# A change to a kernel

A Trainium2 kernel in Tile. Each change is traced through the code before it is run; then its result is given, and at the end why.

## The inputs

From the reference program:

~~~python
D_MODEL = 1024
BATCH = 1
SEQ = 512
DEPTH = 2
CHUNK = 64
Q_BLOCK = 128
PLE_DIM = 256
MIX_WIDTH = D_MODEL // 2
POOL_WINDOWS = (2, 4, 8, 16)
POOL_GROUPS = len(POOL_WINDOWS)
POOL_GROUP_DIM = MIX_WIDTH // POOL_GROUPS
CONV_WIDTH = 3
ATTN_HEADS = 4
ATTN_HEAD_DIM = MIX_WIDTH // (2 * ATTN_HEADS)
ATTN_V_DIM = 2 * ATTN_HEAD_DIM
ATTN_QK_WIDTH = ATTN_HEADS * 2 * ATTN_HEAD_DIM
ATTN_V_WIDTH = ATTN_HEADS * ATTN_V_DIM
N_BRANCHES = 3
D_IN = 4 * MIX_WIDTH + 2 * ATTN_QK_WIDTH + ATTN_V_WIDTH + N_BRANCHES * D_MODEL
D_FF = 4 * D_MODEL
EPS = 1e-6
NEG_INF = -1e30
DEPTH_2 = 1
ROPE_THETA = 500000.0
NEG = -1e30
MLA_HEADS = 8
MLA_NOPE = 64
MLA_ROPE = 32
MLA_QK = MLA_NOPE + MLA_ROPE
MLA_V = 64
MLA_Q_LORA = 768
MLA_KV_LORA = 256
NSA_HEADS = 8
NSA_KV_GROUPS = 2
NSA_REP = NSA_HEADS // NSA_KV_GROUPS
NSA_HEAD = 64
NSA_ROT = NSA_HEAD // 4
CMP_LEN = 32
CMP_STRIDE = 16
CMP_HIDDEN = 256
SEL_LEN = 64
SEL_TOP = 8
SEL_Q_BLOCK = 64
WINDOW = 256
N_NSA_BRANCH = 3
N_BRANCH = 2
def setup_inputs(seed=0):
    out = dict(first_inputs(seed))
    for name, value in second_inputs(seed + 1).items():
        if name != "x":
            out[name + "_2"] = value
    return out
def setup_inputs(seed=0):
    import zlib
    import numpy as np
    out = dict(_drawn_inputs(seed))
    spreads = {}
    factors = {'lam_q1': 6.374,
     'lam_q2': 4.282,
     'norm_ple_g': 3.674,
     'ada_b_2': 7.103,
     'norm1_gain_2': 8.0,
     'mla_q_a_gain_2': 8.0,
     'mla_w_q_b_2': 7.754,
     'mla_kv_a_gain_2': 22.473,
     'mla_q_gain_2': 8.0,
     'mla_k_gain_2': 8.0,
     'nsa_q_gain_2': 8.0,
     'nsa_kc_gain_2': 8.0,
     'nsa_ks_gain_2': 35.486,
     'nsa_kw_gain_2': 30.709,
     'cmp_pos_k_2': 8.0,
     'cmp_w1_k_2': 8.0,
     'cmp_w2_k_2': 8.0,
     'cmp_pos_v_2': 8.0,
     'cmp_w1_v_2': 4.433,
     'cmp_w2_v_2': 3.607,
     'norm2_gain_2': 8.0}
    for name, (base, spread) in spreads.items():
        noise = np.random.default_rng([zlib.crc32(name.encode()), seed]).standard_normal(out[name].shape)
        drawn = base * np.exp(spread * noise) if base else spread * noise
        out[name] = __import__('jax').numpy.asarray(drawn.astype(out[name].dtype))
    for name, factor in factors.items():
        out[name] = (out[name] * factor).astype(out[name].dtype)
    return out
~~~

## The kernel

This version passes the check below. Parts that the changes do not touch are left out, as marked.

~~~python
import math
from contextlib import ExitStack
import concourse.bass as bass
import concourse.tile as tile
from concourse import mybir
from concourse._compat import with_exitstack
F32 = mybir.dt.float32
F32R = mybir.dt.float32r
I32 = mybir.dt.int32
AF = mybir.ActivationFunctionType
ALU = mybir.AluOpType
AX = mybir.AxisListType
PSUM = bass.MemoryType.PSUM
EPS = 1e-6
NEG = -1e30
T = 512
NT = 4
KD = 8
UC = 1024
C1 = [("g_mix", 8), ("g_mlp", 8), ("g_ple", 8), ("pool_s", 4), ("conv", 12), ("qg", 1), ("kg", 1), ("sub", 1)]
C2 = [("n1", 8), ("n2", 8), ("qa", 6), ("kva", 2), ("mq", 1), ("mk", 1), ("nq", 1), ("ks", 1), ("kw", 1), ("ada_b", 48)]
ROWS = [("mq_r", 32), ("mk_r", 32), ("ga", 96), ("gb", 96), ("kc_r", 64), ("pos_k", 32), ("pos_v", 32)]
CONST = [("ident", 128), ("causal", 128), ("window", 128), ("chunk", 128), ("cmpm", 128), ("rowok", 1), ("cnt", 16), ("sel", 256), ("inv", 24)]
def _offsets(spec, base=0):
    out = {}
    for n, w in spec:
        out[n] = (base, w)
        base += w
    return out, base
@with_exitstack
def model_kernel(ctx: ExitStack, tc: tile.TileContext, d: dict, out: bass.AP):
    nc = tc.nc
    pe, act, dve, pool, sp = nc.tensor, nc.scalar, nc.vector, nc.gpsimd, nc.sync
    cp = ctx.enter_context(tc.tile_pool(name="cp", bufs=1))
    qp = ctx.enter_context(tc.tile_pool(name="qp", bufs=2))
    wp = ctx.enter_context(tc.tile_pool(name="wp", bufs=2))
    tp = ctx.enter_context(tc.tile_pool(name="tp", bufs=2))
    sm = ctx.enter_context(tc.tile_pool(name="sm", bufs=4))
    dram = ctx.enter_context(tc.tile_pool(name="dram", bufs=1, space=bass.MemoryType.DRAM))
    ps = ctx.enter_context(tc.tile_pool(name="ps", bufs=2, space=PSUM))
    QB = {"u": 4, "qk": 4, "v": 2, "yc": 2, "yab": 2, "m": 2}
    def quad(tag, dt=F32R, name=None):
        return qp.tile([128, 4, T], dt, tag=tag, bufs=QB[tag], name=name or f"q_{tag}")
    def tmp(w=528, name="tmp"):
        return tp.tile([128, 528], F32, tag="tmp", bufs=5, name=name)
    def small(w, name="s"):
        return sm.tile([128, w], F32, tag=f"s{w}", bufs=6, name=f"{name}{w}")
    def acc(name="acc"):
        return ps.tile([128, T], F32, tag="acc", bufs=3, name=name)
    def psT(name="T"):
        return ps.tile([128, T], F32, tag="T", bufs=2, name=name)
    def psS(name="S"):
        return ps.tile([128, T], F32, tag="S", bufs=2, name=name)
    def psP(name="P"):
        return ps.tile([128, T], F32, tag="P", bufs=1, name=name)
    def f(ap):
        return ap.bitcast(F32)
    co, ncst = _offsets(CONST)
    cst = cp.tile([128, ncst], F32, name="cst")
    sp.dma_start(cst, d["cst"])
    def C(n):
        return cst[:, co[n][0] : co[n][0] + co[n][1]]
    c1o, n1 = _offsets(C1)
    c2o, n2 = _offsets(C2)
    cols = cp.tile([128, 2 * n1 + n2], F32, name="cols")
    sp.dma_start(cols, d["cols"])
    def col(layer, n, j=0, w=1):
        if layer < 2:
            b = layer * n1 + c1o[n][0] + j
        else:
            b = 2 * n1 + c2o[n][0] + j
        return cols[:, b : b + w]
    ro, nrow = _offsets(ROWS)
    rows = cp.tile([128, nrow], F32, name="rows")
    sp.dma_start(rows, d["rows"])
    def row(n):
        return rows[:, ro[n][0] : ro[n][0] + ro[n][1]]
    ident = C("ident")
    mk = cp.tile([128, 4, 128], F32R, name="mk")
    act.activation(mk, cst[:, 0:512].rearrange("p (a b) -> p a b", a=4), AF.Copy)
    identR, causalR, windowR, chunkR = (mk[:, i, :] for i in range(4))
    h = []
    def load_h(src):
        q = [quad("m", F32, name=f"h{j}") for j in range(2)]
        h[:] = [q[k // 4][:, k % 4, :] for k in range(KD)]
        for k in range(KD):
            sp.dma_start(h[k], src[k])
    load_h(d["xT"])
    home = [d["xT"]] + [dram.tile([KD, 128, T], F32, name=f"hd{j}") for j in range(2)]
    class W:
        def __init__(self, src, ncols):
            self.p = []
            for a in range(0, ncols, UC):
                w = min(UC, ncols - a)
                raw = wp.tile([128, UC], F32, tag="raw", bufs=3, name="raw")
                sp.dma_start(raw[:, :w], src[:, a : a + w])
                hi = wp.tile([128, UC], F32R, tag="whi", bufs=2, name="whi")
                lo = wp.tile([128, UC], F32R, tag="wlo", bufs=2, name="wlo")
                act.activation(hi[:, :w], raw[:, :w], AF.Copy)
                dve.tensor_sub(lo[:, :w], raw[:, :w], f(hi)[:, :w])
                self.p.append((hi, lo))
        def hi(self, a, w):
            return self.p[a // UC][0][:, a % UC : a % UC + w]
        def lo(self, a, w):
            return self.p[a // UC][1][:, a % UC : a % UC + w]
    def fm(out_ps, w, base, kts, hs, ls, start=True, stop=True):
        n = len(kts)
        for j, k in enumerate(kts):
            a = w.hi(base + j * 128, 128)
            pe.matmul(out_ps, a, hs(k), start=start and j == 0, stop=False)
            pe.matmul(out_ps, a, ls(k), start=False, stop=False)
        for j, k in enumerate(kts):
            pe.matmul(out_ps, w.lo(base + j * 128, 128), hs(k), start=False, stop=stop and j == n - 1)
    def tm(units, per, width, nk, hs, ls):
        o = [acc(), acc(), acc(), psP()]
        k = 0
        for src in units:
            w = W(src, per * width)
            for a in range(per):
                for t in range(NT):
                    s = slice(t * 128, t * 128 + 128)
                    pe.matmul(o[t][:, :width], hs(k)[:, s], w.hi(a * width, width), start=k == 0, stop=False)
                    pe.matmul(o[t][:, :width], hs(k)[:, s], w.lo(a * width, width), start=False, stop=False)
                    pe.matmul(o[t][:, :width], ls(k)[:, s], w.hi(a * width, width), start=False, stop=k == nk - 1)
                k += 1
        return o
    def split(hi, lo, src, scale=None):
        if scale is None:
            act.activation(hi, src, AF.Copy)
            dve.tensor_sub(lo, src, f(hi))
        else:
            act.activation(hi, src, AF.Copy, scale=scale)
            dve.scalar_tensor_tensor(out=lo, in0=src, scalar=scale, in1=f(hi), op0=ALU.mult, op1=ALU.subtract)
    def rsqrt(ss, w, inv_n, p=128):
        a = small(w, "ra")[:p]
        dve.tensor_scalar(a, ss, inv_n, EPS, op0=ALU.mult, op1=ALU.add)
        y = small(w, "ry")[:p]
        u = small(w, "ru")[:p]
        dve.tensor_scalar(u.bitcast(I32), a.bitcast(I32), 1, None, op0=ALU.logical_shift_right)
        dve.tensor_scalar(y.bitcast(I32), u.bitcast(I32), -1.0, float(0x5F3759DF), op0=ALU.mult, op1=ALU.add)
        for _ in range(3):
            dve.scalar_tensor_tensor(out=u, in0=y, scalar=-0.5, in1=y, op0=ALU.mult, op1=ALU.mult)
            dve.tensor_mul(u, u, a)
            dve.scalar_tensor_tensor(out=y, in0=u, scalar=1.5, in1=y, op0=ALU.add, op1=ALU.mult)
        return y
    def sumsq_step(box, src, first):
        if first:
            box.append(tp.tile([128, T], F32, tag="ss", bufs=1, name="ss"))
            act.activation(box[0], src, AF.Square)
        else:
            q = tmp()[:, :T]
            act.activation(q, src, AF.Square)
            dve.tensor_add(box[0], box[0], q)
    def tok_cols(box, inv_n, p_rows=128):
        t = psT()
        for j in range(NT):
            pe.transpose(t[:, j * 128 : j * 128 + 128], box[0][:, j * 128 : j * 128 + 128], ident)
        ss = small(4)
        dve.tensor_reduce(ss, t.rearrange("p (a b) -> p a b", a=NT), axis=AX.X, op=ALU.add)
        return rsqrt(ss, 4, inv_n)
    def tok_bcast(rc):
        t = psT()
        for j in range(NT):
            pe.transpose(t[:, j * 128 : j * 128 + 128], rc[:, j : j + 1].to_broadcast([128, 128]), ident)
        R = tp.tile([128, T], F32, tag="R", bufs=1, name="R")
        act.activation(R, t, AF.Copy)
        return R
    class Norm:
        def __init__(self, layer, gname):
            self.layer, self.g = layer, gname
            self.q = [quad("u", name=f"u{j}") for j in range(4)]
            self.box = []
        def hs(self, k):
            return self.q[k // 4][:, k % 4, :]
        def ls(self, k):
            return self.q[2 + k // 4][:, k % 4, :]
        def step(self, k):
            split(self.hs(k), self.ls(k), h[k], col(self.layer, self.g, k))
            sumsq_step(self.box, h[k], k == 0)
        def finish(self):
            self.rc = tok_cols(self.box, 1.0 / 1024)
            self.R = tok_bcast(self.rc)
    ang = cp.tile([128, 5, 24], F32, name="ang")
    posi = cp.tile([128, 5], I32, name="posi")
    sp.dma_start(posi, d["pos"])
    posf = cp.tile([128, 5], F32, name="posf")
    dve.tensor_copy(posf, posi)
    for j in range(5):
        dve.tensor_scalar(ang[:, j, :], C("inv"), posf[:, j : j + 1], None, op0=ALU.mult)
    turn = cp.tile([128, 5, 24], F32, name="turn")
    BIG = 12582912.0
# ... lines 192 to 197 left out
    for cw in (CW1, CW2, CW3):
        dve.scalar_tensor_tensor(out=ang, in0=turn, scalar=-cw, in1=ang, op0=ALU.mult, op1=ALU.add)
    dve.tensor_scalar(ang, ang, 3.1415925, -3.1415925, op0=ALU.min, op1=ALU.max)
    cosT = cp.tile([128, 5, 24], F32, name="cosT")
    sinT = cp.tile([128, 5, 24], F32, name="sinT")
    act.activation(sinT, ang, AF.Sin)
    act.activation(ang, ang, AF.Abs)
    dve.tensor_scalar(ang, ang, -1.0, math.pi / 2, op0=ALU.mult, op1=ALU.add)
    act.activation(cosT, ang, AF.Sin)
    mod = cp.tile([128, 48], F32, name="mod")
    ctile = cp.tile([128, 1024], F32, name="ctile")
    sp.dma_start(ctile, d["c"])
    ct2 = wp.tile([128, UC], F32, tag="raw", bufs=3, name="ct2")
    act.activation(ct2[:, :1024], ctile, AF.Tanh, scale=0.5)
    dve.scalar_tensor_tensor(out=ctile, in0=ct2[:, :1024], scalar=1.0, in1=ctile, op0=ALU.add, op1=ALU.mult)
    dve.tensor_scalar(ctile, ctile, 0.5, None, op0=ALU.mult)
    ada_left = list(range(48))
    def ada_step(n=1):
        for _ in range(min(n, len(ada_left))):
            j = ada_left.pop(0)
            w = wp.tile([128, UC], F32, tag="raw", bufs=3, name="adaw")
            sp.dma_start(w[:, :1024], d["ada"][j])
            dve.scalar_tensor_tensor(
                out=w[:, :1024], in0=w[:, :1024], scalar=1.0, in1=ctile, op0=ALU.mult, op1=ALU.mult,
                accum_out=mod[:, j : j + 1],
            )
    def softmax_part(S, nk, E, sums, off=0):
        m = small(1, "mx")
        dve.tensor_reduce(m, S[:, off:nk], axis=AX.X, op=ALU.max, negate=True)
        act.activation(E[:, off:nk], S[:, off:nk], AF.Exp, bias=m, accum_out=sums)
    def newE():
        return tp.tile([128, T], F32, tag="E", bufs=3, name="E")
    def transposed(E, lo_k, nk):
        t = psT()
        for b in range(lo_k, nk):
            s = slice(b * 128, b * 128 + 128)
            pe.transpose(t[:, s], E[:, s], ident)
        ah = tp.tile([128, T], F32R, tag="ath", bufs=2, name="ath")
        al = tp.tile([128, T], F32R, tag="atl", bufs=2, name="atl")
        s = slice(lo_k * 128, nk * 128)
        split(ah[:, s], al[:, s], t[:, s])
        return ah, al
    norm = Norm(0, "g_mix")
    for k in range(KD):
        norm.step(k)
    for L in range(2):
        lam_init = 0.8 - 0.6 * math.exp(-0.3 * L)
        norm.finish()
        u, R, rc = norm, norm.R, norm.rc
        lamt = tmp()[:, :256]
        sp.dma_start(lamt, d["lam"][L])
        lv = lamt.rearrange("p (a b c) -> p a b c", a=2, b=2)
        lp = tmp()[:, :128].rearrange("p (a c) -> p a c", a=2)
# ... lines 251 to 254 left out
        lam = cp.tile([128, 1], F32, name=f"lam{L}")
        dve.tensor_sub(lam, le[:, 0:1], le[:, 1:2])
        dve.tensor_scalar(lam, lam, lam_init, None, op0=ALU.add)
        qg8 = cp.tile([128, 1], F32, name=f"qg8{L}")
        dve.tensor_scalar(qg8, col(L, "qg"), 0.125, None, op0=ALU.mult)
        subg = cp.tile([128, 1], F32, name=f"subg{L}")
        dve.tensor_scalar(subg, col(L, "sub"), 1.0 - lam_init, None, op0=ALU.mult)
        qk = {}
        for ci, nm in enumerate("qk"):
            o = tm([d["qkv"][L, ci, j] for j in range(4)], 2, 512, 8, u.hs, u.ls)
            th, tl = quad("qk", name=nm + "h"), quad("qk", name=nm + "l")
            g = qg8 if nm == "q" else col(L, "kg")
            for t in range(NT):
                z = tmp()[:, :T]
                q = tmp()[:, :T]
                act.activation(q, o[t], AF.Square, scale=rc[:, t : t + 1])
                act.activation(z, o[t], AF.Copy, scale=rc[:, t : t + 1])
                ss = small(8)
                dve.tensor_reduce(ss, q.rearrange("p (a b) -> p a b", a=8), axis=AX.X, op=ALU.add)
                rs = rsqrt(ss, 8, 1.0 / 64)
                zv = z.rearrange("p (a b) -> p a b", a=8)
                dve.tensor_tensor(out=zv, in0=zv, in1=rs.unsqueeze(2).to_broadcast([128, 8, 64]), op=ALU.mult)
                tt = psT()
                for hh in range(4):
# ... lines 279 to 285 left out
        for t in range(NT):
            split(vh[:, t, :], vl[:, t, :], o[t], rc[:, t : t + 1])
        ych, ycl = quad("yc", name="ych"), quad("yc", name="ycl")
        for i in range(NT):
            nk = (i + 1) * 128
            qs = slice(i * 128, i * 128 + 128)
            o = psP()
            for hh in range(4):
                sums = small(2, "sums")
                Es = []
                for b in range(2):
                    r = slice(64 * b, 64 * b + 64)
                    S = psS()
                    pe.matmul(S[:, :nk], qh[r, hh, qs], kh[r, hh, :nk], start=True, stop=False)
                    pe.matmul(S[:, :nk], qh[r, hh, qs], kl[r, hh, :nk], start=False, stop=False)
                    pe.matmul(S[:, :nk], ql[r, hh, qs], kh[r, hh, :nk], start=False, stop=False)
                    pe.matmul(S[:, qs], identR, chunkR, start=False, stop=True)
                    E = newE()
                    softmax_part(S, nk, E, sums[:, b : b + 1])
# ... lines 305 to 312 left out
                ah, al = transposed(Es[0], 0, i + 1)
                ov = o[:, hh * 128 : hh * 128 + 128]
                for b in range(i + 1):
                    ks = slice(b * 128, b * 128 + 128)
                    vs = slice(hh * 128, hh * 128 + 128)
                    pe.matmul(ov, ah[:, ks], vh[:, b, vs], start=b == 0, stop=False)
                    pe.matmul(ov, ah[:, ks], vl[:, b, vs], start=False, stop=False)
                    pe.matmul(ov, al[:, ks], vh[:, b, vs], start=False, stop=b == i)
            q = tmp()[:, :T]
            act.activation(q, o, AF.Square)
# ... lines 323 to 326 left out
            dve.tensor_tensor(
                out=y.rearrange("p (a b) -> p a b", a=4), in0=o.rearrange("p (a b) -> p a b", a=4),
                in1=rs.unsqueeze(2).to_broadcast([128, 4, 128]), op=ALU.mult,
            )
            tt = psT()
            for hh in range(4):
                pe.transpose(tt[:, hh * 128 : hh * 128 + 128], y[:, hh * 128 : hh * 128 + 128], ident)
            split(ych[:, :, qs], ycl[:, :, qs], tt.rearrange("p (a b) -> p a b", a=4), subg)
        def proj(n):
            w = W(d["wfm"][L, n], 1024)
            o = acc()
            fm(o, w, 0, range(8), u.hs, u.ls)
            return o
        yah, yal = quad("yab", name="yah"), quad("yab", name="yal")
        pw = W(d["pw"][L], 512)
        for g, win in enumerate((2, 4, 8, 16)):
            o = proj(g)
            a = tmp()
            pool.memset(a[:, :16], 0.0)
            dve.tensor_mul(a[:, 16:], o, R)
            cur, width = a, 1
            while width < win:
                nxt = tmp()
                dve.tensor_add(nxt[:, 2 * width - 1 :], cur[:, 2 * width - 1 :], cur[:, width - 1 : 528 - width])
                cur, width = nxt, 2 * width
            fix = small(16, "fix")
            dve.tensor_mul(fix[:, :win], cur[:, 16 : 16 + win], C("cnt")[:, :win])
            dve.tensor_sub(fix[:, :win], fix[:, :win], a[:, 16 : 16 + win])
            dve.scalar_tensor_tensor(out=cur[:, 16:], in0=cur[:, 16:], scalar=1.0 / win, in1=a[:, 16:], op0=ALU.mult, op1=ALU.subtract)
            dve.tensor_copy(cur[:, 16 : 16 + win], fix[:, :win])
            ph = tp.tile([128, T], F32R, tag="ath", bufs=2, name="ph")
            pl = tp.tile([128, T], F32R, tag="atl", bufs=2, name="pl")
            split(ph, pl, cur[:, 16:])
            o2 = acc()
            pe.matmul(o2, pw.hi(g * 128, 128), ph, start=True, stop=False)
            pe.matmul(o2, pw.hi(g * 128, 128), pl, start=False, stop=False)
            pe.matmul(o2, pw.lo(g * 128, 128), ph, start=False, stop=True)
            split(yah[:, g, :], yal[:, g, :], o2, col(L, "pool_s", g))
        m = [quad("m", F32, name=f"m{j}") for j in range(2)]
        def branch(bi, yh, yl, last):
            for n2_ in range(4):
                gates = []
                for a in range(2):
                    n = 2 * n2_ + a
                    o = proj(16 + bi * 8 + n)
                    z = tp.tile([128, T], F32, tag="gate", bufs=2, name="gate")
                    dve.tensor_mul(z, o, R)
                    act.activation(z, z, AF.Tanh, scale=0.5)
                    gates.append(z)
                w = W(d["wbr"][L, bi, n2_], 1024)
                for a in range(2):
                    n = 2 * n2_ + a
                    o = acc()
                    fm(o, w, a * 512, range(4), lambda k: yh[:, k, :], lambda k: yl[:, k, :])
                    mv = m[n // 4][:, n % 4, :]
                    if bi == 0:
                        dve.scalar_tensor_tensor(out=mv, in0=gates[a], scalar=1.0, in1=o, op0=ALU.add, op1=ALU.mult)
                    else:
                        dve.scalar_tensor_tensor(out=gates[a], in0=gates[a], scalar=1.0, in1=o, op0=ALU.add, op1=ALU.mult)
                        dve.tensor_add(mv, mv, gates[a])
                    if last:
                        split(mq[n // 4][:, n % 4, :], mq[2 + n // 4][:, n % 4, :], mv, 0.5)
        branch(0, yah, yal, False)
        ybh, ybl = quad("yab", name="ybh"), quad("yab", name="ybl")
        for g in range(4):
# ... lines 392 to 396 left out
            z = tmp()
            pool.memset(z[:, :2], 0.0)
            dve.tensor_mul(z[:, 2 : 2 + T], z1[:, :T], R)
            y = tmp()[:, :T]
            act.activation(y, z[:, 2 : 2 + T], AF.Copy, scale=col(L, "conv", 2 * 4 + g))
            dve.scalar_tensor_tensor(out=y, in0=z[:, 1 : 1 + T], scalar=col(L, "conv", 4 + g), in1=y, op0=ALU.mult, op1=ALU.add)
            dve.scalar_tensor_tensor(out=y, in0=z[:, 0:T], scalar=col(L, "conv", g), in1=y, op0=ALU.mult, op1=ALU.add)
            ob = proj(8 + g)
            dve.tensor_mul(y, y, R)
            dve.tensor_mul(y, y, ob)
            split(ybh[:, g, :], ybl[:, g, :], y)
        branch(1, ybh, ybl, False)
        mq = [quad("qk", name=f"mq{j}") for j in range(4)]
        branch(2, ych, ycl, True)
        load_h(home[L])
        norm = Norm(L, "g_mlp")
        for n in range(KD):
            w = W(d["wo"][L, n], 1024)
            o = acc()
            fm(o, w, 0, range(8), lambda k: mq[k // 4][:, k % 4, :], lambda k: mq[2 + k // 4][:, k % 4, :])
            dve.tensor_add(h[n], h[n], o)
            norm.step(n)
        norm.finish()
        u, R = norm, norm.R
# ... lines 421 to 423 left out
        for half in range(2):
            hd = [quad("qk", name="hd") for _ in range(4)] + [quad("v", name="hd") for _ in range(2)] + [quad("yc", name="hd") for _ in range(2)]
            for n in range(16):
                w = W(d["up"][L, half * 16 + n], 1024)
                o = acc()
                fm(o, w, 0, range(8), u.hs, u.ls)
                a = tmp()[:, :T]
                act.activation(a, o, AF.Relu)
                dve.tensor_mul(a, a, o)
                split(hd[n // 4][:, n % 4, :], hd[4 + n // 4][:, n % 4, :], a)
                ada_step()
            if half:
                nxt = Norm(L, "g_ple")
            for n in range(KD):
                o = acc()
                for c in range(2):
                    w = W(d["down"][L, half, n, c], 1024)
                    fm(
                        o, w, 0, range(c * 8, c * 8 + 8),
                        lambda k: hd[k // 4][:, k % 4, :], lambda k: hd[4 + k // 4][:, k % 4, :],
                        start=c == 0, stop=c == 1,
                    )
# ... lines 446 to 448 left out
                if half:
                    nxt.step(n)
        norm = nxt
        norm.finish()
        u, R = norm, norm.R
        pq = quad("yab", name="pq")
        for k in range(2):
            t = tmp()[:, :T]
            sp.dma_start(t, d["pT"][L, k])
            split(pq[:, k, :], pq[:, 2 + k, :], t)
        if L == 0:
            nxt = Norm(1, "g_mix")
        else:
            nxt, box = None, []
        for n4 in range(2):
            pj = W(d["ple"][L, n4], 1024)
            for a in range(4):
                n = 4 * n4 + a
                w = W(d["pg"][L, n], 1024)
                o = acc()
                fm(o, w, 0, range(8), u.hs, u.ls)
                z = tp.tile([128, T], F32, tag="gate", bufs=2, name="gate")
                dve.tensor_mul(z, o, R)
                act.activation(z, z, AF.Tanh, scale=0.5)
                o2 = acc()
                fm(o2, pj, a * 256, range(2), lambda k: pq[:, k, :], lambda k: pq[:, 2 + k, :])
                dve.scalar_tensor_tensor(out=z, in0=z, scalar=1.0, in1=o2, op0=ALU.add, op1=ALU.mult)
                dve.scalar_tensor_tensor(out=h[n], in0=z, scalar=0.5, in1=h[n], op0=ALU.mult, op1=ALU.add)
                sp.dma_start(home[L + 1][n], h[n])
                if nxt:
                    nxt.step(n)
                else:
                    sumsq_step(box, h[n], n == 0)
        norm = nxt
    ada_step(48)
    dve.tensor_add(mod, mod, col(2, "ada_b", 0, 48))
    a1 = cp.tile([128, 8], F32, name="a1")
    dve.scalar_tensor_tensor(out=a1, in0=mod[:, 8:16], scalar=1.0, in1=col(2, "n1", 0, 8), op0=ALU.add, op1=ALU.mult)
    a2 = cp.tile([128, 8], F32, name="a2")
    dve.scalar_tensor_tensor(out=a2, in0=mod[:, 32:40], scalar=1.0, in1=col(2, "n2", 0, 8), op0=ALU.add, op1=ALU.mult)
    mqg = cp.tile([128, 1], F32, name="mqg")
    dve.tensor_scalar(mqg, col(2, "mq"), 96 ** -0.5, None, op0=ALU.mult)
    nqg = cp.tile([128, 1], F32, name="nqg")
    dve.tensor_scalar(nqg, col(2, "nq"), 0.125, None, op0=ALU.mult)
    class Modulated:
        def __init__(self, box, a, sh):
            R = tok_bcast(tok_cols(box, 1.0 / 1024))
            self.q = [quad("u", name=f"u{j}") for j in range(4)]
            for k in range(KD):
                t = tmp()[:, :T]
                dve.tensor_mul(t, h[k], R)
                dve.tensor_scalar(t, t, a[:, k : k + 1], mod[:, sh + k : sh + k + 1], op0=ALU.mult, op1=ALU.add)
                split(self.hs(k), self.ls(k), t)
        def hs(self, k):
            return self.q[k // 4][:, k % 4, :]
        def ls(self, k):
            return self.q[2 + k // 4][:, k % 4, :]
    u = Modulated(box, a1, 0)
    def proj2(n):
        w = W(d["w2fm"][n], 1024)
        o = acc()
        fm(o, w, 0, range(8), u.hs, u.ls)
        return o
    cq = [quad("qk", name=f"c{j}") for j in range(4)]
    def ch(k):
        return cq[k // 4][:, k % 4, :]
    def cl(k):
        return cq[2 + k // 4][:, k % 4, :]
    rcs = []
    for n0, nn, nm in ((0, 6, "qa"), (6, 2, "kva")):
        box = []
        for n in range(nn):
            o = proj2(n0 + n)
            split(ch(n0 + n), cl(n0 + n), o, col(2, nm, n))
            sumsq_step(box, o, n == 0)
        y = tok_cols(box, 1.0 / (128 * nn))
        keep = cp.tile([128, 4], F32, name=f"rc_{nm}")
# ... lines 526 to 528 left out
    G = cp.tile([128, 4, 24], F32, name="G")
    kpe = cp.tile([128, 4, 32], F32, name="kpe")
    pess = cp.tile([128, 4], F32, name="pess")
    vnsa = quad("v", name="vnsa")
    vn = vnsa.rearrange("p t (a b c) -> p t a b c", a=4, b=2)
    o = tm([d["w2c"][j] for j in range(4)], 2, 312, 8, u.hs, u.ls)
    def rope(dst, src, c, s, shape):
        hw = shape[-1]
        w = tmp()[:, : 2 * shape[0] * hw].rearrange("p (x a b) -> p x a b", x=2, a=shape[0])
# ... lines 538 to 560 left out
    for half in range(2):
# ... lines 562 to 608 left out
        for i in range(NT):
# ... lines 610 to 613 left out
            for hh in range(4):
                S = psS()
# ... lines 616 to 619 left out
                E = newE()
# ... lines 621 to 632 left out
            dve.tensor_reduce(yv, o.rearrange("p (a c b) -> p a b c", a=4, c=2), axis=AX.X, op=ALU.add)
            dve.tensor_tensor(out=yv, in0=yv, in1=rr.unsqueeze(2).to_broadcast([128, 4, 64]), op=ALU.mult)
            tt = psT()
            for c in range(2):
                pe.transpose(tt[:, c * 128 : c * 128 + 128], y[:, c * 128 : c * 128 + 128], ident)
            split(
                ymh[:, 2 * half : 2 * half + 2, qs], yml[:, 2 * half : 2 * half + 2, qs],
                tt[:, :256].rearrange("p (a b) -> p a b", a=2),
# ... lines 641 to 643 left out
    for ci in range(2):
        o = tm([d["w2ab"][ci, j] for j in range(4)], 2, 384, 8, u.hs, u.ls)
        for t in range(NT):
            z = tmp()[:, :384]
            q = tmp()[:, :384]
            act.activation(q, o[t][:, :384], AF.Square)
            act.activation(z, o[t][:, :384], AF.Copy)
            ss = small(6)
            dve.tensor_reduce(ss, q.rearrange("p (a b) -> p a b", a=6), axis=AX.X, op=ALU.add)
            rs = rsqrt(ss, 6, 1.0 / 64)
            zv = z.rearrange("p (a b) -> p a b", a=6)
            dve.tensor_tensor(out=zv, in0=zv, in1=rs.unsqueeze(2).to_broadcast([128, 6, 64]), op=ALU.mult)
            zr = zv[:, :, 0:16]
            dve.tensor_tensor(out=zr, in0=zr, in1=row("gb" if ci else "ga").rearrange("p (a b) -> p a b", a=6), op=ALU.mult)
            rope(zr, zr, cosT[:, t, 16:24], sinT[:, t, 16:24], (6, 8))
            tt = psT()
            for hh in range(3):
                pe.transpose(tt[:, hh * 128 : hh * 128 + 128], z[:, hh * 128 : hh * 128 + 128], ident)
            s = slice(t * 128, t * 128 + 128)
            tv = tt[:, :384].rearrange("p (a b) -> p a b", a=3)
            if ci == 0:
                split(nqh[:, 0:3, s], nql[:, 0:3, s], tv, nqg)
            else:
                split(nqh[:, 3, s], nql[:, 3, s], tv[:, 0], nqg)
                split(nkq[:, 0, s], nkq[:, 2, s], tv[:, 1], col(2, "ks"))
                split(nkq[:, 1, s], nkq[:, 3, s], tv[:, 2], col(2, "kw"))
    kcb = cp.tile([128, 2, 64], F32R, name="kcb")
    pool.memset(f(kcb), 0.0)
    vcb = quad("v", name="vcb")[:, 0:2, :]
    vcv = vcb.rearrange("p g (r c e) -> p g r c e", r=4, c=2)
    pool.memset(f(vcb), 0.0)
    def fold(o, w, name):
        t = tmp()[:64, :w]
        act.activation(t, o[64:128, :w], AF.Copy)
        z = tmp()[:64, :w]
        dve.tensor_add(z, t, o[0:64, :w])
        return z
    for which in range(2):
        o = proj2(8 + which)
        xs = quad("m", name="xs")
        x = xs.rearrange("p a b -> p (a b)").rearrange("p (j c s) -> p j c s", j=16, c=2)
        X = wp.tile([128, UC], F32, tag="raw", bufs=3, name="X").rearrange("p (j g n) -> p j g n", j=16, g=2)
        pool.memset(X[:, :, :, 31:32], 0.0)
        pr = row("pos_k" if which == 0 else "pos_v").rearrange("p (a j) -> p a j", a=2)
        ov = o.rearrange("p (n j a) -> p a j n", j=8, a=2)
        for g in range(2):
            for par in range(2):
                gs = slice(64 * g, 64 * g + 64)
                for jj in range(2):
                    dve.tensor_tensor(
                        out=X[64 * par : 64 * par + 64, 8 * jj : 8 * jj + 8, g, 0:31], in0=ov[gs, par, :, jj : jj + 31],
                        in1=pr[gs, par, 8 * jj : 8 * jj + 8].unsqueeze(2).to_broadcast([64, 8, 31]), op=ALU.add,
                    )
        Xf = X.rearrange("p j g n -> p j (g n)")
        act.activation(x[:, :, 0, :], Xf, AF.Copy)
        dve.tensor_sub(x[:, :, 1, :], Xf, f(x[:, :, 0, :]))
        xl = xs.rearrange("p a b -> p (a b)").rearrange("p (j c) -> p j c", j=16)
        o = psP()
        for j4 in range(4):
            w = W(d["w1"][which, j4], 1024)
            for j in range(4):
                jj = 4 * j4 + j
                pe.matmul(o[:, :256], xl[:, jj, :], w.hi(j * 256, 256), start=jj == 0, stop=False)
                pe.matmul(o[:, :256], xl[:, jj, :], w.lo(j * 256, 256), start=False, stop=jj == 15)
        z = fold(o, 256, "hid")
        th = tmp()[:64, :256]
        act.activation(th, z, AF.Tanh, scale=0.5)
        dve.scalar_tensor_tensor(out=z, in0=th, scalar=1.0, in1=z, op0=ALU.add, op1=ALU.mult)
        tt = psT()
        for c in range(2):
            pe.transpose(tt[:, c * 64 : c * 64 + 64], z[:, c * 128 : c * 128 + 128], ident[:64, :64])
        hsx = tp.tile([128, T], F32R, tag="ath", bufs=2, name="hs")[:, :256].rearrange("p (a b c) -> p a b c", a=2, b=2)
        split(hsx[:, :, 0, :], hsx[:, :, 1, :], tt[:, :128].rearrange("p (a b) -> p a b", a=2), 0.5)
        w = W(d["wc2"][which], 128)
        o = psP()
        for c in range(2):
            lt = hsx[:, c, :, :].rearrange("p a b -> p (a b)")
            pe.matmul(o[:, :64], lt, w.hi(c * 64, 64), start=c == 0, stop=False)
            pe.matmul(o[:, :64], lt, w.lo(c * 64, 64), start=False, stop=c == 1)
        z = fold(o, 64, "kc")
        if which == 0:
            q = tmp()[:64, :64]
            ss = small(1, "kcs")
            act.activation(q, z, AF.Square, accum_out=ss[:64])
            rs = rsqrt(ss[:64], 1, 1.0 / 64, p=64)
            kd = tmp()[:64, :128]
            dve.tensor_scalar(kd[:, :64], z, rs, None, op0=ALU.mult)
            dve.tensor_mul(kd[:, :64], kd[:, :64], row("kc_r")[:64])
            kr = kd[:, 0:16].unsqueeze(1)
            rope(kr, kr, cosT[:64, 4, 16:24], sinT[:64, 4, 16:24], (1, 8))
            dve.tensor_copy(kd[:, 64:128], kd[:, :64])
            tt = psT()
            pe.transpose(tt[:, :64], kd, ident[:64, :64])
            for g in range(2):
                rs_, cs_ = slice(64 * g, 64 * g + 64), slice(32 * g, 32 * g + 32)
                split(kcb[rs_, 0, cs_], kcb[rs_, 1, cs_], tt[rs_, cs_])
        else:
            for g in range(2):
                tt = psT()
                pe.matmul(tt[:, :64], C("sel")[:64, g * 128 : g * 128 + 128], z, start=True, stop=True)
                for r in range(4):
                    rs_ = slice(32 * r, 32 * r + 32)
                    split(vcv[rs_, g, r, 0, :], vcv[rs_, g, r, 1, :], tt[rs_, :64])
    ynh, ynl = quad("yab", name="ynh"), quad("yab", name="ynl")
    for i in range(NT):
        nk = (i + 1) * 128
        w0 = max(0, i - 2) * 128
        qs = slice(i * 128, i * 128 + 128)
        S = psS()
        for r in range(4):
# ... lines 754 to 780 left out
        for g in range(2):
# ... lines 782 to 785 left out
            for r in range(4):
                for br in range(2):
                    k0 = 0 if br == 0 else w0
                    S = psS()
# ... lines 790 to 795 left out
                    E = newE()
# ... lines 797 to 821 left out
    for bi, (yh, yl) in enumerate(((ymh, yml), (ynh, ynl))):
        if bi == 1:
            mq = [quad("qk", name=f"mq{j}") for j in range(4)]
        for n2_ in range(4):
            gates = []
            for a in range(2):
                o = proj2(10 + bi * 8 + 2 * n2_ + a)
                z = tp.tile([128, T], F32, tag="gate", bufs=2, name="gate")
# ... lines 830 to 852 left out
    for part, (k0, kn_) in enumerate(((0, 16), (16, 6))):
        hd = [quad("qk", name="hd") for _ in range(4)] + [quad("v", name="hd") for _ in range(2)] + [quad("yc", name="hd") for _ in range(2)]
        for n in range(kn_):
# ... lines 856 to 858 left out
            z = tp.tile([128, T], F32, tag="gate", bufs=2, name="gate")
# ... lines 860 to 878 left out
def layout(inputs):
# ... lines 880 to 882 left out
    def fmu(w):
        K, N = w.shape
        return w.reshape(K // 128, 128, N // 128, 128).transpose(2, 1, 0, 3).reshape(N // 128, 128, K)
    def tmu(w, per):
        K, N = w.shape
        return w.reshape(K // 128 // per, per, 128, N).transpose(0, 2, 1, 3).reshape(K // 128 // per, 128, per * N)
    def colsof(v):
        return v.reshape(-1, 128).T
# ... lines 891 to 897 left out
    def pairs(w):
        x = fmu(w)
        return x.reshape(4, 2, 128, 512).transpose(0, 2, 1, 3).reshape(4, 128, 1024)
# ... lines 901 to 909 left out
    for l in range(2):
        c += [colsof(g["norm_mix_g"][l]), colsof(g["norm_mlp_g"][l]), colsof(g["norm_ple_g"][l]), colsof(g["pool_scale"][l])]
        c += [colsof(g["conv_w"][l].reshape(-1))]
        c += [np.tile(g["q_norm_g"][l], 2)[:, None], np.tile(g["k_norm_g"][l], 2)[:, None], g["sub_norm_g"][l][:, None]]
# ... lines 914 to 917 left out
    for n in ("nsa_q_gain_2", "nsa_ks_gain_2", "nsa_kw_gain_2"):
        c += [np.tile(np.concatenate([one(16), g[n][0][16:]]), 2)[:, None]]
# ... lines 920 to 922 left out
    r = [g["mla_q_gain_2"][0][64:], g["mla_k_gain_2"][0][64:], np.tile(q, 6), np.concatenate([np.tile(q, 2), np.tile(ks, 2), np.tile(kw, 2)])]
    r += [g["nsa_kc_gain_2"][0]]
    r = [np.broadcast_to(x[None], (128, x.size)) for x in r]
    for n in ("cmp_pos_k_2", "cmp_pos_v_2"):
        r += [np.tile(g[n][0].reshape(16, 2, 64).transpose(2, 1, 0).reshape(64, 32), (2, 1))]
# ... lines 928 to 953 left out
    pt[:64, 4] = np.tile(pos[ends], 2)
# ... lines 955 to 974 left out
def kernel(**inputs):
    import concourse.bacc as bacc
    import numpy as np
    from concourse.bass_utils import run_bass_kernel_spmd
    arrays = layout(inputs)
    nc = bacc.Bacc("TRN2", target_bir_lowering=False, num_devices=1)
    d = {n: nc.dram_tensor(n, a.shape, mybir.dt.from_np(a.dtype), kind="ExternalInput").ap() for n, a in arrays.items()}
    out = nc.dram_tensor("out", (8, 128, T), F32, kind="ExternalOutput").ap()
    with tile.TileContext(nc) as tc:
        model_kernel(tc, d, out)
    r = run_bass_kernel_spmd(nc, [arrays], core_ids=[0])
    return np.ascontiguousarray(r.results[0]["out"].reshape(1024, T).T)[None]
~~~

## The check

Each version is built for the chip and then run in the instruction-level simulator with its race detector on. The run must end, and the outputs must be finite and agree with the reference within bounds. A version can fail by a data race, a semaphore race, a deadlock, NaN or inf, wrong values, a read of memory that it has not written, or a refusal by the build. The simulator fills memory that was never written with NaN and refuses most reads of bytes that still belong to an earlier tile. Tile gives a tile its slot at its first write; tiles of one tag take their slots in the order in which the code first writes them, while other ready work may be reordered; a deadlock over slots is found when the kernel is built.

## Change 1, to the kernel above

~~~diff
--- before.py
+++ after.py
@@ -16,7 +16,7 @@
 T = 512
 NT = 4
 KD = 8
-UC = 1024
+UC = 512
 C1 = [("g_mix", 8), ("g_mlp", 8), ("g_ple", 8), ("pool_s", 4), ("conv", 12), ("qg", 1), ("kg", 1), ("sub", 1)]
 C2 = [("n1", 8), ("n2", 8), ("qa", 6), ("kva", 2), ("mq", 1), ("mk", 1), ("nq", 1), ("ks", 1), ("kw", 1), ("ada_b", 48)]
 ROWS = [("mq_r", 32), ("mk_r", 32), ("ga", 96), ("gb", 96), ("kc_r", 64), ("pos_k", 32), ("pos_v", 32)]
@@ -88,34 +88,37 @@
     load_h(d["xT"])
     home = [d["xT"]] + [dram.tile([KD, 128, T], F32, name=f"hd{j}") for j in range(2)]
     class W:
-        def __init__(self, src, ncols):
+        def __init__(self, src, ncols, width=128):
             self.p = []
-            for a in range(0, ncols, UC):
-                w = min(UC, ncols - a)
-                raw = wp.tile([128, UC], F32, tag="raw", bufs=3, name="raw")
+            self.step = UC // width * width
+            for a in range(0, ncols, self.step):
+                w = min(self.step, ncols - a)
+                raw = wp.tile([128, UC], F32, tag="raw", bufs=4, name="raw")
                 sp.dma_start(raw[:, :w], src[:, a : a + w])
-                hi = wp.tile([128, UC], F32R, tag="whi", bufs=2, name="whi")
-                lo = wp.tile([128, UC], F32R, tag="wlo", bufs=2, name="wlo")
+                hi = wp.tile([128, UC], F32R, tag="whi", bufs=3, name="whi")
+                lo = wp.tile([128, UC], F32R, tag="wlo", bufs=3, name="wlo")
                 act.activation(hi[:, :w], raw[:, :w], AF.Copy)
                 dve.tensor_sub(lo[:, :w], raw[:, :w], f(hi)[:, :w])
                 self.p.append((hi, lo))
         def hi(self, a, w):
-            return self.p[a // UC][0][:, a % UC : a % UC + w]
+            return self.p[a // self.step][0][:, a % self.step : a % self.step + w]
         def lo(self, a, w):
-            return self.p[a // UC][1][:, a % UC : a % UC + w]
+            return self.p[a // self.step][1][:, a % self.step : a % self.step + w]
     def fm(out_ps, w, base, kts, hs, ls, start=True, stop=True):
         n = len(kts)
-        for j, k in enumerate(kts):
-            a = w.hi(base + j * 128, 128)
-            pe.matmul(out_ps, a, hs(k), start=start and j == 0, stop=False)
-            pe.matmul(out_ps, a, ls(k), start=False, stop=False)
-        for j, k in enumerate(kts):
-            pe.matmul(out_ps, w.lo(base + j * 128, 128), hs(k), start=False, stop=stop and j == n - 1)
+        for c in range(0, n, 4):
+            part = list(enumerate(kts))[c : c + 4]
+            for j, k in part:
+                a = w.hi(base + j * 128, 128)
+                pe.matmul(out_ps, a, hs(k), start=start and j == 0, stop=False)
+                pe.matmul(out_ps, a, ls(k), start=False, stop=False)
+            for j, k in part:
+                pe.matmul(out_ps, w.lo(base + j * 128, 128), hs(k), start=False, stop=stop and j == n - 1)
     def tm(units, per, width, nk, hs, ls):
         o = [acc(), acc(), acc(), psP()]
         k = 0
         for src in units:
-            w = W(src, per * width)
+            w = W(src, per * width, width)
             for a in range(per):
                 for t in range(NT):
                     s = slice(t * 128, t * 128 + 128)
@@ -204,22 +207,24 @@
     act.activation(ang, ang, AF.Abs)
     dve.tensor_scalar(ang, ang, -1.0, math.pi / 2, op0=ALU.mult, op1=ALU.add)
     act.activation(cosT, ang, AF.Sin)
-    mod = cp.tile([128, 48], F32, name="mod")
+    mod2 = cp.tile([128, 2, 48], F32, name="mod")
     ctile = cp.tile([128, 1024], F32, name="ctile")
     sp.dma_start(ctile, d["c"])
-    ct2 = wp.tile([128, UC], F32, tag="raw", bufs=3, name="ct2")
-    act.activation(ct2[:, :1024], ctile, AF.Tanh, scale=0.5)
-    dve.scalar_tensor_tensor(out=ctile, in0=ct2[:, :1024], scalar=1.0, in1=ctile, op0=ALU.add, op1=ALU.mult)
+    for j in range(2):
+        cv = ctile[:, j * 512 : j * 512 + 512]
+        ct2 = tmp()[:, :512]
+        act.activation(ct2, cv, AF.Tanh, scale=0.5)
+        dve.scalar_tensor_tensor(out=cv, in0=ct2, scalar=1.0, in1=cv, op0=ALU.add, op1=ALU.mult)
     dve.tensor_scalar(ctile, ctile, 0.5, None, op0=ALU.mult)
-    ada_left = list(range(48))
+    ada_left = [(a, j) for j in range(48) for a in range(2)]
     def ada_step(n=1):
         for _ in range(min(n, len(ada_left))):
-            j = ada_left.pop(0)
-            w = wp.tile([128, UC], F32, tag="raw", bufs=3, name="adaw")
-            sp.dma_start(w[:, :1024], d["ada"][j])
+            a, j = ada_left.pop(0)
+            w = wp.tile([128, UC], F32, tag="raw", bufs=4, name="adaw")
+            sp.dma_start(w, d["ada"][j][:, a * UC : a * UC + UC])
             dve.scalar_tensor_tensor(
-                out=w[:, :1024], in0=w[:, :1024], scalar=1.0, in1=ctile, op0=ALU.mult, op1=ALU.mult,
-                accum_out=mod[:, j : j + 1],
+                out=w, in0=w, scalar=1.0, in1=ctile[:, a * UC : a * UC + UC], op0=ALU.mult, op1=ALU.mult,
+                accum_out=mod2[:, a, j : j + 1],
             )
     def softmax_part(S, nk, E, sums, off=0):
         m = small(1, "mx")
@@ -338,7 +343,11 @@
             fm(o, w, 0, range(8), u.hs, u.ls)
             return o
         yah, yal = quad("yab", name="yah"), quad("yab", name="yal")
-        pw = W(d["pw"][L], 512)
+        pwr = tmp()[:, :T]
+        sp.dma_start(pwr, d["pw"][L])
+        pwh = tp.tile([128, T], F32R, tag="pwh", bufs=1, name="pwh")
+        pwl = tp.tile([128, T], F32R, tag="pwl", bufs=1, name="pwl")
+        split(pwh, pwl, pwr)
         for g, win in enumerate((2, 4, 8, 16)):
             o = proj(g)
             a = tmp()
@@ -354,13 +363,13 @@
             dve.tensor_sub(fix[:, :win], fix[:, :win], a[:, 16 : 16 + win])
             dve.scalar_tensor_tensor(out=cur[:, 16:], in0=cur[:, 16:], scalar=1.0 / win, in1=a[:, 16:], op0=ALU.mult, op1=ALU.subtract)
             dve.tensor_copy(cur[:, 16 : 16 + win], fix[:, :win])
-            ph = tp.tile([128, T], F32R, tag="ath", bufs=2, name="ph")
-            pl = tp.tile([128, T], F32R, tag="atl", bufs=2, name="pl")
+            ph = tp.tile([128, T], F32R, tag="ph", bufs=1, name="ph")
+            pl = tp.tile([128, T], F32R, tag="pl", bufs=1, name="pl")
             split(ph, pl, cur[:, 16:])
             o2 = acc()
-            pe.matmul(o2, pw.hi(g * 128, 128), ph, start=True, stop=False)
-            pe.matmul(o2, pw.hi(g * 128, 128), pl, start=False, stop=False)
-            pe.matmul(o2, pw.lo(g * 128, 128), ph, start=False, stop=True)
+            pe.matmul(o2, pwh[:, g * 128 : g * 128 + 128], ph, start=True, stop=False)
+            pe.matmul(o2, pwh[:, g * 128 : g * 128 + 128], pl, start=False, stop=False)
+            pe.matmul(o2, pwl[:, g * 128 : g * 128 + 128], ph, start=False, stop=True)
             split(yah[:, g, :], yal[:, g, :], o2, col(L, "pool_s", g))
         m = [quad("m", F32, name=f"m{j}") for j in range(2)]
         def branch(bi, yh, yl, last):
@@ -431,7 +440,7 @@
                 act.activation(a, o, AF.Relu)
                 dve.tensor_mul(a, a, o)
                 split(hd[n // 4][:, n % 4, :], hd[4 + n // 4][:, n % 4, :], a)
-                ada_step()
+                ada_step(2)
             if half:
                 nxt = Norm(L, "g_ple")
             for n in range(KD):
@@ -480,7 +489,9 @@
                 else:
                     sumsq_step(box, h[n], n == 0)
         norm = nxt
-    ada_step(48)
+    ada_step(96)
+    mod = cp.tile([128, 48], F32, name="mod")
+    dve.tensor_add(mod, mod2[:, 0], mod2[:, 1])
     dve.tensor_add(mod, mod, col(2, "ada_b", 0, 48))
     a1 = cp.tile([128, 8], F32, name="a1")
     dve.scalar_tensor_tensor(out=a1, in0=mod[:, 8:16], scalar=1.0, in1=col(2, "n1", 0, 8), op0=ALU.add, op1=ALU.mult)
@@ -682,21 +693,22 @@
         o = proj2(8 + which)
         xs = quad("m", name="xs")
         x = xs.rearrange("p a b -> p (a b)").rearrange("p (j c s) -> p j c s", j=16, c=2)
-        X = wp.tile([128, UC], F32, tag="raw", bufs=3, name="X").rearrange("p (j g n) -> p j g n", j=16, g=2)
-        pool.memset(X[:, :, :, 31:32], 0.0)
         pr = row("pos_k" if which == 0 else "pos_v").rearrange("p (a j) -> p a j", a=2)
         ov = o.rearrange("p (n j a) -> p a j n", j=8, a=2)
-        for g in range(2):
-            for par in range(2):
-                gs = slice(64 * g, 64 * g + 64)
-                for jj in range(2):
+        for jj in range(2):
+            X = tmp()[:, :T].rearrange("p (j g n) -> p j g n", j=8, g=2)
+            pool.memset(X[:, :, :, 31:32], 0.0)
+            js = slice(8 * jj, 8 * jj + 8)
+            for g in range(2):
+                for par in range(2):
+                    gs = slice(64 * g, 64 * g + 64)
                     dve.tensor_tensor(
-                        out=X[64 * par : 64 * par + 64, 8 * jj : 8 * jj + 8, g, 0:31], in0=ov[gs, par, :, jj : jj + 31],
-                        in1=pr[gs, par, 8 * jj : 8 * jj + 8].unsqueeze(2).to_broadcast([64, 8, 31]), op=ALU.add,
+                        out=X[64 * par : 64 * par + 64, :, g, 0:31], in0=ov[gs, par, :, jj : jj + 31],
+                        in1=pr[gs, par, js].unsqueeze(2).to_broadcast([64, 8, 31]), op=ALU.add,
                     )
-        Xf = X.rearrange("p j g n -> p j (g n)")
-        act.activation(x[:, :, 0, :], Xf, AF.Copy)
-        dve.tensor_sub(x[:, :, 1, :], Xf, f(x[:, :, 0, :]))
+            Xf = X.rearrange("p j g n -> p j (g n)")
+            act.activation(x[:, js, 0, :], Xf, AF.Copy)
+            dve.tensor_sub(x[:, js, 1, :], Xf, f(x[:, js, 0, :]))
         xl = xs.rearrange("p a b -> p (a b)").rearrange("p (j c) -> p j c", j=16)
         o = psP()
         for j4 in range(4):
~~~

### Trace

1. The diff, in order.
 - `UC` goes from 1024 to 512, so one W piece is 512 columns (2 KiB per partition).
 - `W` gains `width` and `self.step`. Tag `raw` goes from 3 to 4 slots, `whi` and `wlo` from 2 to 3.
 - `fm` walks its k tiles in chunks of four, hi products and then lo products per chunk. `tm` passes `width` to `W`.
 - `mod` becomes `mod2` [128,2,48]. `ct2` moves from `raw` to `tmp`, in two halves. `ada_left` holds 96 pairs.
 - `pw` leaves `W` for `pwr` (tmp), `pwh` and `pwl`. `ph` and `pl` get their own one-slot tags.
 - `ada_step(2)` and `ada_step(96)` replace the old counts, and `mod` is created late from the two halves of `mod2`.
 - `X` moves from `raw` to `tmp`, in two halves over `jj`.

2. Piece indexing. Can a slice cross a piece?
 - Default width 128 gives step 512//128*128 = 512. `fm` takes `base + j*128`: with base 0 and eight tiles, j=0..3 read piece 0 at 0, 128, 256, 384, and j=4..7 read piece 1 at the same offsets.
 - `branch` uses base `a * 512`, so a=1 reads only piece 1. `ple` uses `a * 256` with two tiles: a=0 covers 0–255, a=1 256–511, a=2 and 3 piece 1.
 - `w1` uses `w.hi(j * 256, 256)`: j=1 is 256–511, j=2 starts piece 1. `wc2` has one piece of 128.
 - `tm` with width 512 has step 512, with 312 step 312, with 384 step 384. `per=2` gives two pieces, and `w.hi(a * width, width)` is piece a from column 0. The loads are src 0–311 and 312–623, or 0–383 and 384–767, all within 512.
 No printed slice crosses. The calls in left-out MLA and second-FFN lines cannot be checked.

3. Accumulation in `fm`. With n=8, `start` is true at c=0, j=0 on the first hi product only, and `stop` on the lo product at j=7, c=4. With n=4 or n=2 there is one chunk and the flags fall as before. The middle matmul at c=4, j=4 has start false, so bits in the bank stay. The group covers one bank, the same terms are summed, and only the order moves; the difference is fp32 rounding.

4. Slots of `whi`/`wlo`: can the `ple` loop deadlock, since `pj` stays live across four `W(d["pg"][L, n], 1024)`?
 - `pj` takes two of three slots, pieces pj0 and pj1. pg0 takes the third. pg1's first write must wait for a slot.
 - pj0 is last read at a=1 and pj1 at a=3, both behind this `pg` product. So the only early release is pg0.
 - In the new `fm` the chunk c=0 reads pg0 hi and lo for j=0..3 and nothing of pg1. Its other operands are `u.hs` and `u.ls`, already written, and an acc slot emptied by earlier work. These matmuls are ready while pg1's ACT and DVE writes wait; other ready work may move past a waiting write. pg0 is then released and pg1 follows.
 - With the old order (all hi before any lo) pg0's lo would be wanted after pg1's hi; the chunking removes that.
 - Does the pool hand out slots strictly in rotation? The old kernel had two slots with `pj` in one for four trips, so the second `pg` had to reuse the other. The allocator takes any freed slot.
 - Last trip: after a=3 both pj pieces are released, and the next `pj` gets its two slots before the next `pg` asks. No cycle appears.

5. Other users of those slots. In `wo`, `up`, `down` and `proj`, each `W` has two pieces, and the third slot prefetches the next piece. `down` makes a second `W` only after the first's `fm`. In `tm`, piece 0 is read for all four t before piece 1. In the pool loop, `pw` no longer holds slots, so `proj(g)` has all three. `raw` is released after its hi and lo writes; `adaw` by its single DVE operation. Neither waits on anything later in its own tag.

6. `pwh`, `pwl`, `ph`, `pl`. `split(pwh, pwl, pwr)` writes both tiles over all 512 columns before the matmuls read `g * 128`. ACT and DVE write F32R SBUF outputs, and PE reads F32R on both sides. `ph` is refilled at g=1 only after the three matmuls of g=0; those need `pwh`, `pwl` and `o2`, none waiting on the refill. For L=1 `pwh` waits for L=0's last product, long issued. `pwr` is one tmp among five; the chain holds about `a`, `cur` and `nxt`, so there is room.

7. `ct2` and ada. Each `cv` half of `ctile` gets (1+tanh)*c and the final 0.5 scales both. `ada_left` begins (0,0),(1,0),(0,1) and ends (1,47): all 96 columns of `mod2` are written once. The up loop calls it 2×2×16 = 64 times with two, so the list empties at the 48th call. The load `d["ada"][j][:, a * UC : a * UC + UC]` covers 0–511 and 512–1023, and the same slice of `ctile` multiplies it. `mod` = half + half equals the old dot product. Its readers `a1`, `a2` and `Modulated` run after it is bound and written.

8. `X`. One half is 8·2·32 = 512 columns. For jj=0 the four adds write n=0..30 for g=0,1 on partitions 0–63 and 64–127; the memset writes n=31 on all 128. So `Xf` is full before ACT reads it. `pr[gs, par, js]` is [64,8], broadcast to [64,8,31], matching `ov[gs, par, :, jj : jj + 31]`, whose end at jj=1 is 32. `x[:, js, 0, :]` is [128,8,64], as is `Xf`; js 0–7 and 8–15 fill all 16. Pool touches only SBUF; DVE has one PSUM input and one SBUF input. The second half takes another tmp slot.

9. Space. `wp` falls from 28 KiB to 20 KiB; the four new `tp` tiles add 8 KiB; `mod2` and `mod` take 576 bytes against 192. Net growth is 384 bytes per partition. The printed tags come to about 205 to 206 KiB against roughly 208, and lines are left out, so a small risk remains.

10. Weighing. No printed step leads to a fault. The riskiest new access is pg1's write while `pj` holds two of three slots; `for c in range(0, n, 4):` closes it by letting pg0 finish first. Residual doubts are unseen `W` calls with wide slices and the small space growth. The forecast is that the version will pass.

Verdict before the run: it passes the check (chance of passing: 82 in 100).

### Result

The version deadlocked.

~~~text
DeadlockException: Deadlock detected!
Tile mod_14870 (needed by I-14871, InstTensorTensor from kernel.py::494) is waiting for a slot of tag 'mod' (without tag= or offset=, a tile's tag is its name) of pool 'cp' (bufs=1); all of that tag's slots are held by mod_119.
Tile whi_15007 (needed by I-15009, InstActivation from kernel.py::100) is waiting for a slot of tag 'whi' (without tag= or offset=, a tile's tag is its name) of pool 'wp' (bufs=3); all of that tag's slots are held by whi_14960, whi_14966, whi_15001.
Tile raw_15089 (needed by I-15090, InstDMACopy from kernel.py::97) is waiting for a slot of tag 'raw' (without tag= or offset=, a tile's tag is its name) of pool 'wp' (bufs=4); all of that tag's slots are held by raw_15005, raw_15041, raw_15047, raw_15083.
Tile tmp_14939 (needed by I-14940, InstTensorTensor from kernel.py::510) is waiting for a slot of tag 'tmp' (without tag= or offset=, a tile's tag is its name) of pool 'tp' (bufs=5); all of that tag's slots are held by tmp_14914, tmp_14919, tmp_14924, tmp_14929, tmp_14934.
If the tiles on a line above must be live at the same time, raise bufs= for their tag or give some of them another tag.
  line 995, in kernel: with tile.TileContext(nc) as tc:
~~~

## Trying a fix

The first line of the message says that tile mod_14870, needed by the `InstTensorTensor` at line 494, waits for tag 'mod' of pool 'cp', which has bufs=1 and whose slot mod_119 holds. No `tag=` is given in `cp`, so a tile's tag is its name. The diff renamed the variable to `mod2` but left `name="mod"` in `mod2 = cp.tile([128, 2, 48], F32, name="mod")`; later `mod = cp.tile([128, 48], F32, name="mod")` asks for the same tag. The add that first writes `mod` reads both halves of `mod2`, so the slot cannot be freed before that add, and the add cannot run without the slot. The whi, raw and tmp lines are likely work queued behind it, since `Modulated` reads `mod`. A repair can give the two tiles different tags; naming the early one `mod2` does so. The other printed `cp` names show no such pair.

~~~diff
--- before.py
+++ after.py
@@ -208,5 +208,5 @@
     dve.tensor_scalar(ang, ang, -1.0, math.pi / 2, op0=ALU.mult, op1=ALU.add)
     act.activation(cosT, ang, AF.Sin)
-    mod2 = cp.tile([128, 2, 48], F32, name="mod")
+    mod2 = cp.tile([128, 2, 48], F32, name="mod2")
     ctile = cp.tile([128, 1024], F32, name="ctile")
     sp.dma_start(ctile, d["c"])
~~~

With separate tags the add at line 494 has a slot of its own while `mod2` is live, and `Modulated` can proceed, which should drain tmp, whi and raw. The cost is one slot of 192 bytes per partition beside the 384 of `mod2`, in a budget that is nearly full. The remaining risk is that space, or a slot cycle in left-out lines that this deadlock hid. Both look less likely than a pass. Chance of passing: 86 in 100.

The patched version passed the check.

The run confirms that separate tags end the deadlock and that the remaining slots and space suffice; the patched version was not run on a chip. The patch cures the fault, adds no order and takes back no part of the change. It gives up one more slot of 192 bytes per partition. The tmp, whi and raw lines were only called likely followers; the pass agrees with that.

## Why change 1 failed

The deciding rule is printed in the message: a tile without `tag=` or `offset=` takes its name as its tag. With `bufs=1`, two tiles of one name can follow each other only if the first is finished with before the second is first written. Before the change `cp` had a single tile named `mod`, and `dve.tensor_add(mod, mod, col(2, "ada_b", 0, 48))` updated it in place, so no second slot was asked for.

On a chip. The build stops while the instructions are being ordered, so no program exists and nothing reaches a chip.

The trace in hindsight. Step 7 went wrong. It closed with "Its readers `a1`, `a2` and `Modulated` run after it is bound and written", which checks the Python binding and takes the slot for granted. Step 1 listed `mod2` and the late `mod` without their `name=` strings. Setting those two strings beside `bufs=1`, and asking what the first write of `mod` reads, would have shown the cycle.

Step 9 repeats the miss: it counts 576 bytes for two tiles, but in the failing version one shared slot of the larger size is 384 bytes, a growth of 192. Its net growth of 384 bytes fits the patched version instead. Step 10's "No printed step leads to a fault" is false too, since both `name="mod"` lines are printed in the diff.

Steps 4 and 5 sought a deadlock only among the multi-slot tags. Step 4's conclusion holds: the patched version keeps `pj` in two of three slots and passes.

To carry over. When a change renames a variable but keeps its `name=`, or adds a second tile to a pool with `bufs=1`, compare the `name=` strings of tiles without `tag=`. If the two share one slot and the later tile's first write reads the earlier tile, or some other use of the earlier tile has to wait for that write, the build deadlocks.
